# A change to a kernel

A Trainium2 kernel in Tile. Each change is traced through the code before it is run; then its result is given, and at the end why.

## The inputs

From the reference program:

~~~python
D_MODEL = 2048
BATCH = 1
SEQ = 256
DEPTH = 1
MEM_LEN = 256
XA_HEADS = 4
XA_HEAD_DIM = D_MODEL // XA_HEADS
MIX_WIDTH = D_MODEL
POOL_WIDTH = MIX_WIDTH // 2
POOL_WINDOWS = (2, 4, 8, 16)
POOL_GROUP = POOL_WIDTH // len(POOL_WINDOWS)
DN_HEAD_DIM = 128
DN_WIDTH = MIX_WIDTH - POOL_WIDTH
DN_HEADS = DN_WIDTH // DN_HEAD_DIM
DN_CONV = 4
DN_CHUNK = 64
IN_WIDTH = POOL_WIDTH + 4 * DN_WIDTH + 2 * DN_HEADS
D_FF = 256 * ((8 * D_MODEL // 3 + 255) // 256)
FFN_CONV = 3
EPS = 1e-6
kernel_name = "hybrid_pool_deltanet_memxattn_convglu"
_drawn_inputs = setup_inputs
def setup_inputs(seed: int = 0) -> dict:
    key = jax.random.key(seed)
    ks = jax.random.split(key, 32)
    f32 = jnp.float32
    def nrm(i, shape, scale):
        return jax.random.normal(ks[i], shape, f32) * scale
    def gain(i, shape):
        return 1.0 + 0.02 * jax.random.normal(ks[i], shape, f32)
    dt = jnp.exp(jax.random.uniform(ks[7], (DEPTH, DN_HEADS), f32) * (math.log(0.1) - math.log(0.001)) + math.log(0.001))
    return {
        "x": nrm(0, (BATCH, SEQ, D_MODEL), 1.0),
        "mem": nrm(1, (BATCH, MEM_LEN, D_MODEL), 1.0),
        "mix_norm_g": gain(2, (DEPTH, D_MODEL)),
        "w_in": nrm(3, (DEPTH, D_MODEL, IN_WIDTH), D_MODEL ** -0.5),
        "w_pool": nrm(4, (DEPTH, len(POOL_WINDOWS), POOL_GROUP, POOL_GROUP), POOL_GROUP ** -0.5),
        "pool_scale": gain(5, (DEPTH, POOL_WIDTH)),
        "dn_conv_w": nrm(6, (DEPTH, DN_CONV, 3 * DN_WIDTH), DN_CONV ** -0.5),
        "dn_a_log": jnp.log(jax.random.uniform(ks[8], (DEPTH, DN_HEADS), f32, 1.0, 16.0)),
        "dn_dt_bias": dt + jnp.log(-jnp.expm1(-dt)),
        "dn_norm_g": gain(9, (DEPTH, DN_HEAD_DIM)),
        "w_mix_out": nrm(10, (DEPTH, MIX_WIDTH, D_MODEL), MIX_WIDTH ** -0.5),
        "xa_norm_g": gain(11, (DEPTH, D_MODEL)),
        "mem_norm_g": gain(12, (D_MODEL,)),
        "w_xq": nrm(13, (DEPTH, D_MODEL, D_MODEL), D_MODEL ** -0.5),
        "w_xkv": nrm(14, (DEPTH, D_MODEL, 2 * D_MODEL), D_MODEL ** -0.5),
        "w_xo": nrm(15, (DEPTH, D_MODEL, D_MODEL), D_MODEL ** -0.5),
        "ffn_norm_g": gain(16, (DEPTH, D_MODEL)),
        "w_gate": nrm(17, (DEPTH, D_MODEL, D_FF), D_MODEL ** -0.5),
        "w_up": nrm(18, (DEPTH, D_MODEL, D_FF), D_MODEL ** -0.5),
        "ffn_conv_w": nrm(19, (DEPTH, FFN_CONV, D_FF), FFN_CONV ** -0.5),
        "ffn_conv_b": nrm(20, (DEPTH, D_FF), 0.01),
        "w_down": nrm(21, (DEPTH, D_FF, D_MODEL), D_FF ** -0.5),
        "final_norm_g": gain(22, (D_MODEL,)),
    }
def setup_inputs(seed=0):
    import zlib
    import numpy as np
    out = dict(_drawn_inputs(seed))
    spreads = {}
    factors = {'mix_norm_g': 3.383,
     'pool_scale': 5.008,
     'dn_norm_g': 6.902,
     'xa_norm_g': 8.0,
     'mem_norm_g': 8.0,
     'ffn_norm_g': 14.463,
     'ffn_conv_b': 39.477,
     'final_norm_g': 7.99}
    for name, (base, spread) in spreads.items():
        noise = np.random.default_rng([zlib.crc32(name.encode()), seed]).standard_normal(out[name].shape)
        drawn = base * np.exp(spread * noise) if base else spread * noise
        out[name] = __import__('jax').numpy.asarray(drawn.astype(out[name].dtype))
    for name, factor in factors.items():
        out[name] = (out[name] * factor).astype(out[name].dtype)
    return out
~~~

## The kernel

This version passes the check below. Parts that the changes do not touch are left out, as marked.

~~~python
from contextlib import ExitStack
import numpy as np
import concourse.bacc as bacc
import concourse.bass as bass
import concourse.tile as tile
from concourse import mybir
from concourse.bass_utils import run_bass_kernel_spmd
F32 = mybir.dt.float32
F32R = mybir.dt.float32r
AF = mybir.ActivationFunctionType
ALU = mybir.AluOpType
AX = mybir.AxisListType
P = 128
D = 2048
T = 256
M = 256
KT = D // P
HEADS = 8
NFF = 44
EPS = 1e-6
PRM = {}
_n = 0
# ... lines 23 to 26 left out
NPRM = _n
CST = {}
# ... lines 29 to 32 left out
NCST = _n
def hybrid_trunk(ctx, tc, a, out):
    nc = tc.nc
    act, dve, pool, pe = nc.scalar, nc.vector, nc.gpsimd, nc.tensor
    per = ctx.enter_context(tc.tile_pool(name="per", bufs=1))
    pre = ExitStack()
    psg = pre.enter_context(tc.tile_pool(name="psg", bufs=3, space=bass.MemoryType.PSUM))
    psd = pre.enter_context(tc.tile_pool(name="psd", bufs=4, space=bass.MemoryType.PSUM))
    pss = pre.enter_context(tc.tile_pool(name="pss", bufs=1, space=bass.MemoryType.PSUM))
    st = pre.enter_context(tc.tile_pool(name="st", bufs=1, side="right"))
    small = [pss, "s", 1]
    def big(name, shape, dt):
        return per.tile(shape, dt, name=name, tag="big", bufs=3)
    def ev(name, n=T):
        return per.tile([P, n], F32, name=name, tag="ev", bufs=4)
    lanes = {}
    def job(lane, gen):
        lanes.setdefault(lane, []).append(gen)
    def advance(lane):
        while lanes.get(lane):
            try:
                next(lanes[lane][0])
                return
            except StopIteration:
                lanes[lane].pop(0)
    def pump(anchor):
        for lane in list(lanes):
            if lanes[lane]:
                with tc.issue_after(anchor.ins):
                    advance(lane)
    def drain(lane):
        while lanes.get(lane):
            advance(lane)
    prm = per.tile([P, NPRM], F32, name="prm")
    cst = per.tile([P, NCST], F32, name="cst")
    def pv(k, i=None, j=None):
        s, e = PRM[k]
        if i is None:
            return prm[:, s:e]
        return prm[:, s + i:s + (i + 1 if j is None else j)]
    def cv(k):
        s, e = CST[k]
        return cst[:, s:e]
    def split(hi, lo, src):
        act.copy(hi, src)
        return dve.tensor_tensor(lo, src, hi.bitcast(F32), ALU.subtract)
    def split_scaled(hi, lo, src, g):
        act.activation(hi, src, AF.Copy, scale=g)
        dve.scalar_tensor_tensor(lo, src, g, hi.bitcast(F32), ALU.mult, ALU.subtract)
    def load_raw(src, shape, name):
        r = st.tile(shape, F32, name=name, tag="raw", bufs=3)
        nc.sync.dma_start(r, src)
        return r
    last_split = [None]
    def wsplit(raw, n, name):
        shape = [P, n, raw.shape[2]]
        out_ = []
        for g in range(0, raw.shape[1], n):
            m = min(n, raw.shape[1] - g)
            hi = st.tile(shape, F32R, name=name + "h", tag="whi", bufs=4)
            lo = st.tile(shape, F32R, name=name + "l", tag="wlo", bufs=4)
            last_split[0] = split(hi[:, :m], lo[:, :m], raw[:, g:g + m])
            out_.append((hi, lo))
        return out_
    def unit(src, name, raw=None):
        if raw is None:
            raw = load_raw(src, [P, src.shape[1], P], name)
        gr = wsplit(raw, 8, name)
        return lambda k: (gr[k // 8][0][:, k % 8, :], gr[k // 8][1][:, k % 8, :])
    def gemm_part(ps, u, src, k0, n, tot):
        i = None
        for k in range(n):
            kk = k0 + k
            h, l = u(k)
            xt = src(kk)
            full = xt.rearrange("p s t -> p (s t)")
            if kk == tot - 1:
                pe.matmul(ps[:, T:], l, xt[:, 0, :], start=False, stop=False)
                i = pe.matmul(ps, h, full, start=False, stop=True)
            else:
                pe.matmul(ps, h, full, start=kk == 0, stop=False)
                i = pe.matmul(ps[:, T:], l, xt[:, 0, :], start=False, stop=False)
            if kk % 16 in (4, 9, 15):
                pump(i)
    def gemm(units, src, nks, name):
        ps = psg.tile([P, 512], F32, name=name, tag="g")
        k0 = 0
        for u, nk in zip(units, nks):
            gemm_part(ps, u, src, k0, nk, sum(nks))
            k0 += nk
        return ps
    def evac(ps, name):
        c = ev(name + "c")
        act.copy(c, ps[:, T:])
        o = ev(name + "m")
        dve.tensor_tensor(o, ps[:, :T], c, ALU.add)
        return o
    def colsum(ps, sqs):
        for t in range(2):
            for n, sq in enumerate(sqs):
                pe.matmul(ps[:, t:t + 1], sq[:, t * P:(t + 1) * P], cv("ones")[:, :1],
                          start=n == 0, stop=n == len(sqs) - 1)
    def rfinish(sums, r, rb, name):
        ms = per.tile([P, 2], F32, name=name + "ms")
# ... lines 137 to 144 left out
        pb = small[0].tile([P, 512], F32, name=name + "pb", tag=small[1], bufs=small[2])
        pe.matmul(pb[:, :T], cv("ones"), dg, start=True, stop=True)
        act.copy(rb, pb[:, :T])
    def rtiles(name, bcast=True):
        r = per.tile([P, 2], F32, name=name + "r")
        return r, per.tile([P, T], F32, name=name + "rb", tag="rb", bufs=2) if bcast else None
    def rnorm(sqs, name, bcast=True):
        r, rb = rtiles(name, bcast)
        def run():
            yield
            ps = small[0].tile([P, 512], F32, name=name + "ps", tag=small[1], bufs=small[2])
            colsum(ps, sqs)
            yield from rfinish(ps[:, :2], r, rb, name)
        return r, rb, run()
    with tc.tile_pool(name="dn", bufs=1, reuse_waits="tile") as dn:
        nc.sync.dma_start(prm, a["prm"])
        hT = big("hT", [P, KT, 2, T], F32R)
        xraw = [st.tile([P, 8, T], F32, name="xraw", tag="raw", bufs=3) for _ in range(2)]
        w0 = st.tile([P, KT, P], F32, name="w0", tag="raw", bufs=3)
        ba = dn.tile([P, KT, 16], F32, name="ba", tag="sq", bufs=1)
        def ld(dst, src, lo, hi):
            nc.sync.dma_start(dst[:, lo:hi], src[:, lo:hi])
# ... lines 167 to 175 left out
        xss = dn.tile([P, 4, T], F32, name="xss", tag="u4", bufs=2)
        bah = dn.tile([P, KT, 16], F32R, name="bah", tag="C", bufs=2)
        bal = dn.tile([P, KT, 16], F32R, name="bal", tag="C", bufs=2)
        hsrc = lambda k: hT[:, k]
        bps = psg.tile([P, 512], F32, name="bps", tag="g")
        ps0 = psg.tile([P, 512], F32, name="in_k", tag="g")
        u0 = [None, None]
        def first(ps, kt, h, l):
            full = hT[:, kt].rearrange("p s t -> p (s t)")
            if kt == KT - 1:
                pe.matmul(ps[:, T:], l, hT[:, kt, 0, :], start=False, stop=False)
                pe.matmul(ps, h, full, start=False, stop=True)
            else:
                pe.matmul(ps, h, full, start=kt == 0, stop=False)
                pe.matmul(ps[:, T:], l, hT[:, kt, 0, :], start=False, stop=False)
        for c in range(4):
# ... lines 192 to 197 left out
            if c == 0:
                pool.tensor_tensor(xss, xc, xc, ALU.mult)
            else:
                pool.tensor_tensor(xsq[:, c * 4:c * 4 + 4], xc, xc, ALU.mult)
                pool.tensor_tensor(xss, xss, xsq[:, c * 4:c * 4 + 4], ALU.add)
            if c % 2 == 1:
                g = c // 2
                hi = st.tile([P, 8, P], F32R, name="w0h", tag="whi", bufs=4)
                lo = st.tile([P, 8, P], F32R, name="w0l", tag="wlo", bufs=4)
# ... lines 207 to 211 left out
        xsum = ev("xsum")
        nc.sync.dma_start(cst, a["cst"])
        rx, rxb, rxrun = rnorm([xsum], "rx")
        sm = lambda name: dn.tile([P, HEADS, 2], F32, name=name)
        beta, sbA, rsA, sbeA, negA = (sm(n) for n in ("beta", "sbA", "rsA", "sbeA", "negA"))
        fl = lambda t: t.rearrange("p h t -> p (h t)")
        eg = dn.tile([P, 2, HEADS, 2], F32, name="eg")
        egc, egs = eg[:, 0], eg[:, 1]
        Dm = [dn.tile([P, 4, P], F32, name=f"Dm{p}") for p in range(4)]
        last_exp = [None]
        def decays():
            bc = dn.tile([16, T], F32, name="bc", tag="xp", bufs=3)
# ... lines 224 to 226 left out
            lps = pss.tile([P, 512], F32, name="lps", tag="s")
            for t in range(2):
                pe.transpose(lps[:, t * 16:(t + 1) * 16], bc[:, t * P:(t + 1) * P], cv("ident")[0:16, 0:16])
            lg = dn.tile([P, 2, 16], F32, name="lg")
# ... lines 231 to 238 left out
            alog = lg[:, :, 8:16].rearrange("p t h -> p h t")
            act.activation(beta, blog, AF.Exp, scale=-1.0)
            dve.tensor_scalar(beta, beta, 1.0, None, ALU.add)
            dve.reciprocal(beta, beta)
            ea = dn.tile([P, 8], F32, name="ea")
# ... lines 244 to 262 left out
            mgr = dn.tile([P, P], F32R, name="mgr", tag="ktok", bufs=1)
# ... lines 264 to 266 left out
            gps = pss.tile([P, 512], F32, name="gps", tag="s")
# ... lines 268 to 271 left out
            for q in range(4):
                gm = dn.tile([P, 4, P], F32, name="gm", tag="sq", bufs=1)
                for i in range(4):
                    dve.tensor_scalar(gm[:, i, :], cv("mle"), ggf[:, q * 4 + i:q * 4 + i + 1], None, ALU.mult)
                gh, gl = (dn.tile([P, 4, P], F32R, name=n, tag="C", bufs=2) for n in ("gh", "gl"))
# ... lines 277 to 279 left out
                dps = psd.tile([P, 512], F32, name="dps", tag="d")
                pe.matmul(dps, mgr, gh.rearrange("p i c -> p (i c)"), start=True, stop=False)
                pe.matmul(dps, mgr, gl.rearrange("p i c -> p (i c)"), start=False, stop=True)
                last_exp[0] = act.activation(Dm[q], dps.rearrange("p (i c) -> p i c", i=4), AF.Exp)
                pool.tensor_tensor(Dm[q], Dm[q], cv("mle").unsqueeze(1).to_broadcast([P, 4, P]), ALU.mult)
        job("dn", decays())
        lvl = cv("lvl").rearrange("p (l c) -> p l c", l=2)
        Yall = dn.tile([P, 16, P], F32, name="Yall")
        Y = [Yall[:, 4 * p:4 * p + 4] for p in range(4)]
        pool.memset(Yall, 0.0)
        kall = dn.tile([P, HEADS, T], F32, name="kall")
        pt = lambda name: psd.tile([P, 4, P], F32, name=name, tag="d")
        st4 = lambda name, tag=None, bufs=1: dn.tile([P, 4, P], F32, name=name, tag=tag or name, bufs=bufs)
        sm4 = lambda name: dn.tile([P, 4], F32, name=name, tag=name, bufs=2)
        junk = lambda: dn.tile([P, P], F32, name="junk", tag="vse", bufs=1)
        def conv_feature(ps, comp, h, dst, name):
            m = evac(ps, name)
            xp = dn.tile([P, T + 3], F32, name=name + "xp", tag="xp", bufs=3)
            pool.memset(xp[:, 0:3], 0.0)
            pool.tensor_tensor(xp[:, 3:], m, rxb, ALU.mult)
            base = (comp * HEADS + h) * 4
            act.activation(dst, xp[:, 0:T], AF.Copy, scale=pv("dn_conv", base))
            for k in range(1, 4):
                dve.scalar_tensor_tensor(dst, xp[:, k:k + T], pv("dn_conv", base + k), dst, ALU.mult, ALU.add)
        U = []
        def key_pair(p):
            if p % 2 == 0:
                U.append(dn.tile([P, 8, P], F32, name="U", tag="u4", bufs=2))
# ... lines 308 to 322 left out
            for j in range(4):
                act.activation(junk(), ktp[:, j], AF.Square, accum_out=kn[:, j:j + 1])
            c = slice(4 * p, 4 * p + 4)
            dve.tensor_scalar(kn, kn, EPS, None, ALU.add)
            sb = fl(sbA)[:, c]
            dve.reciprocal(sb, kn)
            dve.tensor_tensor(sb, sb, fl(beta)[:, c], ALU.mult)
            for j in range(4):
                dve.scalar_tensor_tensor(u4[:, j], raw[:, j], sb[:, j:j + 1], Dm[p][:, j], ALU.mult, ALU.mult)
            pool.tensor_tensor(fl(rsA)[:, c], kn, cv("half")[:, 8:12], ALU.pow)
            dve.tensor_tensor(fl(sbeA)[:, c], sb, fl(egs)[:, c], ALU.mult)
            yield
        scr = ctx.enter_context(tc.tile_pool(name="scr", bufs=1, space=bass.MemoryType.DRAM))
        inv_done = [False] * 4
        def inverses():
            us = scr.tile([P, 16, P], F32, name="us")
            for g in range(2):
                nc.sync.dma_start(us[:, g * 8:(g + 1) * 8, :], U[g])
            W = dn.tile([P, 16, 16], F32, name="W", tag="vse", bufs=1)
            for b in range(8):
                sl = slice(16 * b, 16 * b + 16)
                nc.sync.dma_start(W[sl], us[sl, :, sl].rearrange("r m c -> m r c"))
            V = dn.tile([P, 16, 16], F32, name="V", tag="ktok", bufs=1)
            pool.memset(V, 0.0)
            pool.memset(V.rearrange("p r c -> p (r c)")[:, ::17], 1.0)
            for j in range(15):
                n, w = j + 1, 15 - j
                tmp = dn.tile([P, n, w], F32, name="tmp", tag="Zc", bufs=1)
# ... lines 351 to 353 left out
            vs_ = scr.tile([P, 16, 16], F32, name="vscr")
            nc.sync.dma_start(vs_, V)
            for b in range(8):
                sl = slice(16 * b, 16 * b + 16)
                nc.sync.dma_start(Yall[sl, :, sl], vs_[sl].rearrange("m r c -> r m c"))
            for _ in range(20):
                yield
            for p in range(4):
                u4 = U[p // 2][:, (p % 2) * 4:(p % 2) * 4 + 4]
                for l in range(2):
                    C = st4("C", "C", 2)
                    pool.tensor_tensor(C, u4, lvl[:, l].unsqueeze(1).to_broadcast([P, 4, P]), ALU.mult)
                    Z = st4("Z", "sq")
                    dve.transpose(Z.rearrange("p j c -> p (j c)"), Y[p].rearrange("p j c -> p (j c)"))
# ... lines 368 to 385 left out
                Zc = dn.tile([P, 4, 64], F32, name="Zc", tag="Zc", bufs=1)
                act.copy(Zc[0:64], zp[0:64, :, 0:64])
                yield
                qp = psd.tile([P, 4, 64], F32, name="qp6", tag="d")
# ... lines 390 to 393 left out
                pp_ = psd.tile([P, 4, 64], F32, name="pp6", tag="d")
                for j in range(4):
                    pe.matmul(pp_[0:64, j], Zc[64:128, j], Y[p][64:128, j, 64:128], start=True, stop=True)
                act.activation(Y[p][0:64, :, 64:128], pp_[0:64], AF.Copy, scale=-1.0)
                inv_done[p] = True
        def delta_pair(p, q2, v2, z2):
            hs = (2 * p, 2 * p + 1)
            c = slice(4 * p, 4 * p + 4)
            sb, rs, sbe, neg, ec = (fl(t)[:, c] for t in (sbA, rsA, sbeA, negA, egc))
            kp = kall[:, 2 * p:2 * p + 2, :]
            def more(n):
                if p == 3:
                    for _ in range(n):
                        yield
# ... lines 408 to 418 left out
            dve.tensor_scalar(qn, qn, float(P), float(P) * EPS, ALU.mult, ALU.add)
            pool.tensor_tensor(sq_, qn, cv("half")[:, :4], ALU.pow)
            raw = pt("raw_kq")
            for j in range(4):
# ... lines 423 to 429 left out
            R = st4("R")
            for j in range(4):
                act.activation(R[:, j], vps[:, j], AF.Copy, scale=rs[:, j:j + 1])
            kps = psd.tile([P, 512], F32, name="kps", tag="d")
            for i in range(2):
                pe.transpose(kps[:, i * P:(i + 1) * P], kp[:, i, 0:P], cv("ident"))
            kt_ = dn.tile([P, 2, P], F32, name="ktok", tag="ktok", bufs=1)
# ... lines 437 to 442 left out
            wps = psd.tile([P, 2, P], F32, name="wps", tag="d")
# ... lines 444 to 446 left out
            vse = dn.tile([P, 2, P], F32, name="vse", tag="vse", bufs=1)
            for i in range(2):
                act.activation(vse[:, i], wps[:, i], AF.Copy, scale=sbe[:, 2 * i:2 * i + 1])
            for i in range(2):
                dve.tensor_scalar(vs[:, 2 * i], wps[:, i], sb[:, 2 * i:2 * i + 1], None, ALU.mult)
            yield
            yield
            sps = psd.tile([P, 2, P], F32, name="sps", tag="d")
            for i in range(2):
                pe.matmul(sps[:, i], kt_[:, i], vse[:, i], start=True, stop=True)
            S = dn.tile([P, 2, P], F32, name="S", tag="vse", bufs=1)
# ... lines 458 to 460 left out
            cps = psd.tile([P, 2, 2, P], F32, name="cps", tag="d")
            for i in range(2):
                for s_, t_ in enumerate((kp, q2)):
                    pe.matmul(cps[:, s_, i], t_[:, i, P:], S[:, i], start=True, stop=True)
            qse = dn.tile([P, 2, P], F32, name="qse", tag="ktok", bufs=1)
            for i in range(2):
                j = 2 * i + 1
                dve.scalar_tensor_tensor(R[:, j], cps[:, 0, i], neg[:, j:j + 1], R[:, j], ALU.mult, ALU.add)
                act.activation(qse[:, i], cps[:, 1, i], AF.Copy, scale=ec[:, j:j + 1])
            yield
            yield
            yield from more(2)
            w1 = psd.tile([P, 2, P], F32, name="w1", tag="d")
# ... lines 474 to 493 left out
            dve.tensor_scalar(f1, f1, 1.0 / P, EPS, ALU.mult, ALU.add)
            pool.tensor_tensor(f2, f1, cv("half")[:, :4], ALU.pow)
            dve.tensor_tensor(f2, f2, sq_, ALU.mult)
            for j in range(4):
# ... lines 498 to 509 left out
        def pool_out(n, mx, wp):
            for _ in range(6 + n):
                yield
            for o_ in range(2):
                wu = lambda k: (wp[:, 0, k, o_ * P:(o_ + 1) * P], wp[:, 1, k, o_ * P:(o_ + 1) * P])
                ps = psd.tile([P, 512], F32, name="pool", tag="d")
                gemm_part(ps, wu, lambda k: mx[k], 0, 2, 2)
                f = n * 2 + o_
                c = ev("pc")
                act.activation(c, ps[:, T:], AF.Copy, scale=pv("pool_scale", f))
                yt = ev("py")
                dve.scalar_tensor_tensor(yt, ps[:, :T], pv("pool_scale", f), c, ALU.mult, ALU.add)
                split(yT[:, f, 0, :], yT[:, f, 1, :], yt)
        def pool_group(n):
            wpr = load_raw(a["w_pool"][n], [P, 2, 256], "wp")
            wp = dn.tile([P, 2, 2, 256], F32R, name="wp", tag="u4", bufs=2)
            split(wp[:, 0], wp[:, 1], wpr)
            mx = [dn.tile([P, 2, T], F32R, name="mx", tag="C", bufs=2) for _ in range(2)]
            for c in range(2):
                f = n * 2 + c
                ps = gemm([unit(a["w_in"][f], "wi")], hsrc, [KT], "in_u")
                m = evac(ps, "u")
                A = dn.tile([P, T + 16], F32, name="pA", tag="xp", bufs=3)
                pool.memset(A[:, 0:16], 0.0)
                pool.tensor_tensor(A[:, 16:], m, rxb, ALU.mult)
                src = A
                for l in range(n + 1):
                    s = 1 << l
                    lo = 2 * s - 1
                    B = dn.tile([P, T + 16], F32, name="pB", tag="xp", bufs=3)
                    pool.tensor_tensor(B[:, lo:], src[:, lo:], src[:, lo - s:T + 16 - s], ALU.add)
                    src = B
                w = 2 << n
                mt = ev("mt")
                dve.scalar_tensor_tensor(mt, src[:, 16:], 1.0 / w, A[:, 16:], ALU.mult, ALU.subtract)
                m16 = dn.tile([P, 16], F32, name="m16", tag="m16", bufs=1)
                dve.tensor_tensor(m16, src[:, 16:32], cv("inv")[:, n * 16:(n + 1) * 16], ALU.mult)
                dve.tensor_tensor(mt[:, 0:16], m16, A[:, 16:32], ALU.subtract)
                split(mx[c][:, 0, :], mx[c][:, 1, :], mt)
            job("pool", pool_out(n, mx, wp))
        rm, rmb = rtiles("rm")
        mbox = []
        def memory():
            mT = big("mT", [P, KT, 2, T], F32R)
            mbox.append(mT)
            msum = dn.tile([P, 2], F32, name="msum")
            for c in range(2):
# ... lines 557 to 559 left out
                for k in range(8):
                    kt = c * 8 + k
                    split_scaled(mT[:, kt, 0, :], mT[:, kt, 1, :], raw[:, k, :], pv("mem_g", kt))
                    if k % 2 == 1:
                        act.activation(raw[:, k - 1:k + 1], raw[:, k - 1:k + 1], AF.Square)
                        yield
                        for j in ((1,) if k == 1 else (k - 1, k)):
                            pool.tensor_tensor(raw[:, 0], raw[:, 0], raw[:, j], ALU.add)
                        yield
                yield
                ps = pss.tile([P, 512], F32, name="mps", tag="s")
                colsum(ps, [raw[:, 0, :]])
                if c == 0:
                    dve.tensor_copy(msum, ps[:, :2])
                else:
                    dve.tensor_tensor(msum, ps[:, :2], msum, ALU.add)
            yield from rfinish(msum, rm, rmb, "rm")
        for h in range(HEADS):
            ps = ps0 if h == 0 else gemm([unit(a["w_in"][16 + h], "wi")], hsrc, [KT], "in_k")
            if h > 1:
                conv_feature(ps, 1, h, kall[:, h, :], "ck")
# ... lines 581 to 587 left out
        for p in range(4):
            q2, v2, z2 = (dn.tile([P, 2, T], F32, name=n, tag=n, bufs=b) for n, b in (("q2", 2), ("v2", 1), ("z2", 2)))
            for nm, fb, comp, dst in (("q", 8, 0, q2), ("v", 24, 2, v2)):
                for i in range(2):
                    h = 2 * p + i
                    ps = gemm([unit(a["w_in"][fb + h], "wi")], hsrc, [KT], "in_" + nm)
                    conv_feature(ps, comp, h, dst[:, i, :], "c" + nm)
            for i in range(2):
                ps = gemm([unit(a["w_in"][32 + 2 * p + i], "wi")], hsrc, [KT], "in_z")
                m = evac(ps, "z")
                pool.tensor_tensor(z2[:, i, :], m, rxb, ALU.mult)
            if yT is None:
                yT = big("yT", [P, KT, 2, T], F32R)
            job("dp", delta_pair(p, q2, v2, z2))
            if p == 1:
# ... lines 603 to 606 left out
        KV = big("KV", [P, 2, 16, T], F32)
        Kt = KV[:, 0]
        Vt = KV[:, 1].rearrange("p a b -> p (a b)").rearrange("p (m d) -> p m d", m=2)
        for f in range(16):
            ps = gemm([unit(a["w_k"][f], "wk")], lambda k: mT[:, k], [KT], "kk")
            if f == 0:
                drain("mem")
            m = evac(ps, "k")
            pool.tensor_tensor(Kt[:, f, :], m, rmb, ALU.mult)
        for n in range(4):
            pvs = [psd.tile([P, 512], F32, name="pvs", tag="d") for _ in range(2)]
            for kg in range(4):
                raw = load_raw(a["w_v"][n, kg], [P, 4, 512], "wv")
                gr = wsplit(raw, 2, "wv")
                for k in range(4):
                    kt = kg * 4 + k
                    h, l = gr[k // 2][0][:, k % 2, :], gr[k // 2][1][:, k % 2, :]
                    for m_ in range(2):
                        s = slice(m_ * P, (m_ + 1) * P)
                        pe.matmul(pvs[m_], mT[:, kt, 0, s], h, start=kt == 0, stop=False)
                        pe.matmul(pvs[m_], mT[:, kt, 0, s], l, start=False, stop=False)
                        i = pe.matmul(pvs[m_], mT[:, kt, 1, s], h, start=False, stop=kt == KT - 1)
                    if kt % 2 == 1:
                        pump(i)
            for m_ in range(2):
                act.activation(Vt[:, m_, n * 512:(n + 1) * 512], pvs[m_], AF.Copy, scale=rm[:, m_:m_ + 1])
        drain("dn")
        drain("dp")
        drain("pool")
    xp_ = ctx.enter_context(tc.tile_pool(name="xres", bufs=1, reuse_waits="tile"))
    xres = xp_.tile([P, KT, T], F32, name="xres")
    for c in range(2):
        nc.sync.dma_start(xres[:, c * 8:(c + 1) * 8, :], a["xT"][c])
    def residual(ps, f, sqa, name):
        dve.tensor_tensor(xres[:, f, :], ps[:, :T], xres[:, f, :], ALU.add)
        dve.tensor_tensor(xres[:, f, :], ps[:, T:], xres[:, f, :], ALU.add)
        if f == 0:
            act.activation(sqa, xres[:, f, :], AF.Square)
            return
        s = ev(name + "s")
        act.activation(s, xres[:, f, :], AF.Square)
        pool.tensor_tensor(sqa, sqa, s, ALU.add)
    def ssum(name, n=1):
        return [xp_.tile([P, T], F32, name=f"{name}{i}", tag=f"ssum{i}", bufs=1) for i in range(n)]
    sq2 = ssum("sq2")
    h2T = big("h2T", [P, KT, 2, T], F32R)
    for f in range(16):
        ps = gemm([unit(a["w_mix"][f], "wm")], lambda k: yT[:, k], [KT], "mix")
        residual(ps, f, sq2[0], "mix")
        split_scaled(h2T[:, f, 0, :], h2T[:, f, 1, :], xres[:, f, :], pv("xa_g", f))
    r2, _, r2run = rnorm(sq2, "r2", False)
    job("r", r2run)
    hc = [None]
    hps = []
    def stationary(f):
        j = f // 4
        if f == 0:
            hps.append(big("hP", [P, 2, KT, T], F32R))
            hps.append(big("hS", [P, 2, 4, 4, 2 * P], F32R))
        hP, hS = hps
        if f % 4 == 0:
            hc[0] = hq.tile([P, 4, T], F32, name="hc", tag="hc", bufs=2)
        h = hc[0]
        act.activation(h[:, f % 4, :], xres[:, f, :], AF.Copy, scale=pv("ffn_g", f))
        if f % 4 != 3:
            return
        split(hP[:, 0, 4 * j:4 * j + 4], hP[:, 1, 4 * j:4 * j + 4], h)
        a11, a12, a21, a22 = (h[:, k:k + 2, t * P:(t + 1) * P] for t in range(2) for k in (0, 2))
        ss = hq.tile([P, 4, 2, P], F32, name="ss", tag="ss", bufs=1)
        s5, s6, s7, s3 = (ss[:, w] for w in range(4))
        pool.tensor_tensor(s5, a21, a22, ALU.subtract)
        dve.tensor_tensor(s7, a11, a21, ALU.subtract)
        pool.tensor_tensor(s6, a11, s5, ALU.subtract)
        dve.tensor_tensor(s3, a12, s6, ALU.subtract)
        fl4 = ss.rearrange("p w k t -> p w (k t)")
        split(hS[:, 0, j], hS[:, 1, j], fl4)
    oT = big("oT", [P, KT, 2, T], F32R)
    with tc.tile_pool(name="xa", bufs=1, reuse_waits="tile") as xa:
        sc = xa.tile([P, 2], F32, name="sc")
        nsc = xa.tile([P, 2], F32, name="nsc")
        def attend(h, qh, ql):
            kf = Kt[:, h * 4:h * 4 + 4, :]
            kh, kl = (xa.tile([P, 4, M], F32R, name=n, tag=n, bufs=1) for n in ("kh", "kl"))
            split(kh, kl, kf)
            yield
            sps = psd.tile([P, 2, M], F32, name="scps", tag="d")
            for t in range(2):
                s = slice(t * P, (t + 1) * P)
                for d in range(4):
                    pe.matmul(sps[:, t], qh[:, d, s], kh[:, d, :], start=d == 0, stop=False)
                    pe.matmul(sps[:, t], qh[:, d, s], kl[:, d, :], start=False, stop=False)
                    pe.matmul(sps[:, t], ql[:, d, s], kh[:, d, :], start=False, stop=d == 3)
            mxs = xa.tile([P, 2], F32, name="mxs", tag="mxs", bufs=2)
            dve.tensor_reduce(mxs, sps, AX.X, ALU.max)
            nb = xa.tile([P, 2], F32, name="nb", tag="nb", bufs=2)
            dve.tensor_tensor(nb, mxs, nsc, ALU.mult)
            e = xa.tile([P, 2, M], F32, name="e", tag="e", bufs=1)
            sums = xa.tile([P, 2], F32, name="sums", tag="sums", bufs=2)
            for t in range(2):
                act.activation(e[:, t], sps[:, t], AF.Exp, bias=nb[:, t:t + 1], scale=sc[:, t:t + 1],
                               accum_out=sums[:, t:t + 1])
            rsum = xa.tile([P, 2], F32, name="rsum", tag="rsum", bufs=2)
# ... lines 709 to 711 left out
            vh, vl = (xa.tile([P, 2, 512], F32R, name=n, tag=n, bufs=1) for n in ("vh", "vl"))
# ... lines 713 to 715 left out
            tps = psd.tile([P, 2, T], F32, name="tps", tag="d")
# ... lines 717 to 719 left out
            ph, pl = (xa.tile([P, 2, T], F32R, name=n, tag=n, bufs=1) for n in ("ph", "pl"))
            split(ph, pl, tps)
            yield
            for d2 in range(2):
                ops = psd.tile([P, 2, T], F32, name="ops2", tag="d")
                for d in range(2):
                    c = slice((d2 * 2 + d) * P, (d2 * 2 + d + 1) * P)
                    for m_ in range(2):
                        pe.matmul(ops[:, d], vh[:, m_, c], ph[:, m_, :], start=m_ == 0, stop=False)
# ... lines 729 to 733 left out
        for h in range(4):
            qh, ql = (xa.tile([P, 4, T], F32R, name=n, tag=n, bufs=2) for n in ("qh", "ql"))
            for d in range(4):
                ps = gemm([unit(a["w_xq"][h * 4 + d], "wq")], lambda k: h2T[:, k], [KT], "xq")
                m = evac(ps, "q")
                split(qh[:, d, :], ql[:, d, :], m)
                if h == 0 and d == 0:
                    drain("r")
                    dve.tensor_scalar(sc, r2, 512 ** -0.5, None, ALU.mult)
# ... lines 743 to 747 left out
        for f in range(3):
            u = unit(a["w_xo"][f], "wo")
            ps = psg.tile([P, 512], F32, name="xo", tag="g")
            head.append((u, ps))
            gemm_part(ps, u, osrc, 0, 12, KT)
        drain("xa")
        for f in range(3):
            u, ps = head[f]
            gemm_part(ps, lambda k: u(k + 12), osrc, 12, 4, KT)
            residual(ps, f, sq3[0], "xo")
    hq = pre.enter_context(tc.tile_pool(name="hq", bufs=1, reuse_waits="tile"))
    for f in range(3):
        stationary(f)
    for f in range(3, 16):
        ps = gemm([unit(a["w_xo"][f], "wo")], osrc, [KT], "xo")
        residual(ps, f, sq3[0], "xo")
        stationary(f)
    r3, _, r3run = rnorm(sq3, "r3", False)
    job("r", r3run)
    NB = NFF // 4
    hP, hS = hps
    pre.close()
    pm = ctx.enter_context(tc.tile_pool(name="pm", bufs=1, space=bass.MemoryType.PSUM, reuse_waits="tile"))
    small[:] = [pm, "t", 2]
    fp = ctx.enter_context(tc.tile_pool(name="ff", bufs=1, reuse_waits="tile"))
    ring = big("ring", [P, 8, 1024], F32)
    xspill = scr.tile([2, P, D], F32, name="xspill")
    aspill = scr.tile([NB, P, 4, T], F32, name="aspill")
    bank = lambda name: pm.tile([P, 512], F32, name=name, tag="m", bufs=6)
    turn = lambda name: pm.tile([P, 2, T], F32, name=name, tag="t", bufs=2)
    half = lambda t: slice(t * P, (t + 1) * P)
    def plain(t, k):
        return lambda j, i: (hP[:, 0, 4 * j + k + i, half(t)], hP[:, 1, 4 * j + k + i, half(t)])
    def mixed(w):
        return lambda j, i: (hS[:, 0, j, w, half(i)], hS[:, 1, j, w, half(i)])
    A11, A12, A21, A22 = (plain(t, k) for t in range(2) for k in (0, 2))
    S5, S6, S7, S3 = (mixed(w) for w in range(4))
    def product(ps, stat, j, w, first=False, last=False):
        for i in range(2):
            xh, xl = stat(j, i)
            wh, wl = w[0][:, i], w[1][:, i]
            pe.matmul(ps, xh, wh, start=first and i == 0, stop=False, skip_group_check=True)
            pe.matmul(ps, xh, wl, start=False, stop=False, skip_group_check=True)
            m = pe.matmul(ps, xl, wh, start=False, stop=last and i == 1, skip_group_check=True)
        pump(m)
    head_b = NB - 3
    acts = {}
    def rows_of_x():
        for q in range(8):
            t, n = q % 2, q // 2
            yield
            tp = pm.tile([P, 512], F32, name="xtp", tag="t", bufs=2)
            for i in range(4):
                pe.transpose(tp[:, half(i)], xres[:, 4 * n + i, half(t)], cv("ident"))
            xt = fp.tile([P, 512], F32, name="xt", tag="sg", bufs=2)
            act.copy(xt, tp)
            nc.sync.dma_start(xspill[t, :, n * 512:(n + 1) * 512], xt)
            yield
    def convolve(b, cg, cu):
        if b == head_b:
            ac = acts[b] = fp.tile([P, 4, 2, T], F32R, name="ac", tag="ac", bufs=1)
        else:
            af = acts[b] = fp.tile([P, 4, T], F32, name="af", tag="af", bufs=2)
        for p in range(2):
            yield
            gt, ut = turn("gt"), turn("ut")
            for ps, src in ((gt, cg), (ut, cu)):
                for i in range(2):
                    for t in range(2):
                        pe.transpose(ps[:, i, half(t)], src[t][:, half(2 * p + i)], cv("ident"))
            yield
            sg = fp.tile([P, 2, T], F32, name="sg", tag="sg", bufs=2)
            for i in range(2):
                f = 4 * b + 2 * p + i
                act.activation(sg[:, i], gt[:, i], AF.Identity, bias=pv("ffn_cb", f), scale=pv("ffn_cw", 3 * f + 2))
                for s in (1, 2):
                    dve.scalar_tensor_tensor(sg[:, i, s:], gt[:, i, :T - s], pv("ffn_cw", 3 * f + 2 - s), sg[:, i, s:],
                                             ALU.mult, ALU.add)
                yield
            act.activation(sg, sg, AF.Silu)
            yield
            s = slice(2 * p, 2 * p + 2)
            if b == head_b:
                dve.tensor_tensor(sg, ut, sg, ALU.mult)
                yield
                split(ac[:, s, 0], ac[:, s, 1], sg)
            else:
                dve.tensor_tensor(af[:, s], ut, sg, ALU.mult)
            yield
        if b < head_b:
            nc.sync.dma_start(aspill[b], af)
    raw = lambda b, j, w: fp.tile([P, 2, 512], F32, name="wr", tag="wr", bufs=6)
    def load(b, j, w):
        r = raw(b, j, w)
        nc.sync.dma_start(r, a["w_gu"][b, j, :, w])
        return r
    def parts(src):
        h = fp.tile([P, 2, 512], F32R, name="wh", tag="wh", bufs=5)
        l = fp.tile([P, 2, 512], F32R, name="wl", tag="wl", bufs=5)
        act.copy(h, src)
        dve.tensor_tensor(l, src, h.bitcast(F32), ALU.subtract)
        return h, l
    slot = [0]
    def sumtile():
        slot[0] += 1
        return ring[:, slot[0] % 8].rearrange("p (i c) -> p i c", i=2)
    def results():
        return [fp.tile([P, 512], F32, name=n, tag=n, bufs=1) for n in ("c11", "c12", "c21", "c22", "q1", "u2")]
    job("xr", rows_of_x())
    c11, c12, c21, c22, q1, u2 = results()
    JS, JP = (0,), (1, 2, 3)
    for b in range(NB):
        b1, b3, b5, b6, b7 = (bank(n) for n in ("b1", "b3", "b5", "b6", "b7"))
        t2s, b21s = {}, {}
        for j in JS:
            f_, l_ = j == JS[0], j == JS[-1]
            b11, b22, b12 = load(b, j, 0), load(b, j, 2), load(b, j, 1)
            product(b1, A11, j, parts(b11), first=f_)
            product(b3, S3, j, parts(b22), first=f_)
            t1, t2, t3 = sumtile(), sumtile(), sumtile()
            dve.tensor_tensor(t1, b11, b12, ALU.add)
            product(b5, S5, j, parts(t1), first=f_, last=l_)
            dve.tensor_tensor(t2, t1, b22, ALU.add)
            product(b6, S6, j, parts(t2), first=f_, last=l_)
            dve.tensor_tensor(t3, b12, b22, ALU.add)
            product(b7, S7, j, parts(t3), first=f_)
            t2s[j] = t2
            b21s[j] = load(b, j, 3)
        if b == 0:
# ... lines 877 to 884 left out
        for j in JP:
# ... lines 886 to 897 left out
            product(b7, A22, j, w)
        act.activation(c22, c22, AF.Copy, scale=r3[:, 1:2])
        act.activation(q1, q1, AF.Copy, scale=r3[:, 0:1])
        act.activation(u2, u2, AF.Copy, scale=r3[:, 1:2])
        dve.scalar_tensor_tensor(c12, b3, r3[:, 0:1], q1, ALU.mult, ALU.add)
        dve.scalar_tensor_tensor(c22, b2, r3[:, 1:2], c22, ALU.mult, ALU.add)
        for j in JS:
# ... lines 905 to 907 left out
            product(b7, A22, j, parts(t2s[j]), last=l_)
        act.activation(c11, b1, AF.Copy, scale=r3[:, 0:1])
        dve.scalar_tensor_tensor(c21, b7, r3[:, 1:2], u2, ALU.mult, ALU.subtract)
        job("cv", convolve(b, (c11, c21), (c12, c22)))
    drain("xr")
    arow = big("arow", [P, head_b, 4, T], F32)
    for b in range(head_b):
        nc.sync.dma_start(arow[:, b], aspill[b])
        acts[b] = arow[:, b]
    aring = big("aring", [P, 4, 4, 2, T], F32R)
    fin = big("fin", [P, 3, D], F32)
    for t in range(2):
        nc.sync.dma_start(fin[:, t], xspill[t])
    nc.sync.dma_start(fin[:, 2], a["fin_row"])
    acc = {}
    def accs(n):
        for t in range(2):
            acc[t, n] = bank("acc") if n < 3 else pm.tile([P, 512], F32, name="acc", tag="t", bufs=2)
    accs(0)
    accs(1)
    blocks = [head_b, head_b + 1, *range(head_b), NB - 1]
    order = [b * 4 + i for b in blocks for i in range(4)]
    def both(n):
        b = blocks[n]
        s = aring[:, n % 4]
        split(s[:, :, 0], s[:, :, 1], acts[b])
        acts[b] = s
    def down(k, t, n, w, first, last):
        ah, al = (acts[k // 4][:, k % 4, s, half(t)] for s in range(2))
        wh, wl = (x[:, n % 2] for x in w)
        pe.matmul(acc[t, n], ah, wh, start=first, stop=False)
        pe.matmul(acc[t, n], ah, wl, start=False, stop=False)
        return pe.matmul(acc[t, n], al, wh, start=False, stop=last)
    def rows(k, c):
        rw = fp.tile([P, 2, 512], F32, name="wd", tag="wr", bufs=6)
        nc.sync.dma_start(rw, a["w_down"][k, :, c])
        return parts(rw)
    both(1)
    steps = [(k, c) for c in range(2) for k in order[:4]] + [(k, c) for k in order[4:-2] for c in range(2)]
    for m, (k, c) in enumerate(steps):
        if m == 4:
            drain("cv")
            accs(2)
            accs(3)
        n = blocks.index(k // 4)
        if k % 4 == 2 and c == 0 and 0 < n < NB - 1:
            both(n + 1)
        w = rows(k, c)
        for t in range(2):
            for n in (2 * c, 2 * c + 1):
                i = down(k, t, n, w, k == order[0], False)
            pump(i)
    late = [(k, [rows(k, c) for c in range(2)]) for k in order[-2:]]
    fs = xp_.tile([P, 16], F32, name="fs")
    ssq, msf, rf = fs[:, 0:8].rearrange("p (t n) -> p t n", t=2), fs[:, 8:10], fs[:, 10:12]
    for t in range(2):
        for n in range(4):
            for k, w in late:
                down(k, t, n, w[n // 2], False, k == order[-1])
            c = slice(n * 512, (n + 1) * 512)
            dve.tensor_tensor(fin[:, t, c], acc[t, n], fin[:, t, c], ALU.add)
            junk = fp.tile([P, 512], F32, name="fj", tag="sg", bufs=2)
            act.activation(junk, fin[:, t, c], AF.Square, accum_out=ssq[:, t, n:n + 1])
            if n < 3:
                pool.tensor_tensor(fin[:, t, c], fin[:, t, c], fin[:, 2, c], ALU.mult)
        dve.tensor_reduce(msf[:, t:t + 1], ssq[:, t], AX.X, ALU.add)
        dve.tensor_scalar(msf[:, t:t + 1], msf[:, t:t + 1], 1.0 / D, EPS, ALU.mult, ALU.add)
        pool.tensor_tensor(rf[:, t:t + 1], msf[:, t:t + 1], cv("half")[:, :1], ALU.pow)
        c = slice(3 * 512, D)
        dve.scalar_tensor_tensor(fin[:, t, c], fin[:, t, c], rf[:, t:t + 1], fin[:, 2, c], ALU.mult, ALU.mult)
        nc.sync.dma_start(out[t, :, c], fin[:, t, c])
        c = slice(0, 512)
        act.activation(fin[:, t, c], fin[:, t, c], AF.Copy, scale=rf[:, t:t + 1])
        nc.scalar.dma_start(out[t, :, c], fin[:, t, c])
        c = slice(512, 1536)
        dve.tensor_scalar(fin[:, t, c], fin[:, t, c], rf[:, t:t + 1], None, ALU.mult)
        nc.sync.dma_start(out[t, :, c], fin[:, t, c])
def _constants():
    i = np.arange(P)
    r, c = i[:, None], i[None, :]
    blocks = np.zeros((P, NCST), np.float32)
    def put(k, v):
        s, e = CST[k]
        blocks[:, s:e] = v
    put("ident", r == c)
    put("ones", 1.0)
    put("mle", r <= c)
    put("mgt", r > c)
    lv = []
    for s in (16, 32):
        lv.append((r // (2 * s) == c // (2 * s)) & (r // s % 2 == 0) & (c // s % 2 == 1))
    put("lvl", np.concatenate(lv, 1))
    inv = np.concatenate([1.0 / np.minimum(np.arange(1, 17), w) for w in (2, 4, 8, 16)])
    put("inv", inv[None, :])
    put("half", np.array([-0.5] * 8 + [0.5] * 8)[None, :])
    return blocks
def _layout(inp):
    g = {k: np.asarray(v) for k, v in inp.items()}
    c = np.ascontiguousarray
    feat = lambda w: c(w.reshape(KT, P, -1, P).transpose(2, 1, 0, 3))
    w_in = g["w_in"][0]
    xkv = g["w_xkv"][0]
# ... lines 1010 to 1020 left out
    tok = lambda v: c(v[0].T.reshape(2, 8, P, 256).transpose(0, 2, 1, 3))
    return {
        "xT": tok(g["x"]),
        "memT": tok(g["mem"]),
        "prm": c(prm),
        "cst": _constants(),
        "ba": c(w_in[:, 5120:].reshape(KT, P, 16).transpose(1, 0, 2)),
        "w_in": feat(w_in[:, :5120]),
        "w_pool": c(g["w_pool"][0].reshape(4, 2, P, 256).transpose(0, 2, 1, 3)),
# ... lines 1030 to 1035 left out
        "w_down": c(g["w_down"][0].reshape(NFF, P, 2, 2, 512)),
        "fin_row": c(np.broadcast_to(g["final_norm_g"].reshape(1, D), (P, D))),
    }
def kernel(**inputs):
    nc = bacc.Bacc("TRN2", target_bir_lowering=False, num_devices=1, dynamic_dma_scratch_size=1024)
    arrays = _layout(inputs)
    a = {k: nc.dram_tensor(f"in_{k}", v.shape, mybir.dt.from_np(v.dtype), kind="ExternalInput").ap()
         for k, v in arrays.items()}
    out = nc.dram_tensor("out_0_dram", (2, P, D), F32, kind="ExternalOutput").ap()
    with tile.TileContext(nc) as tc:
        with ExitStack() as ctx:
            hybrid_trunk(ctx, tc, a, out)
    r = run_bass_kernel_spmd(nc, [{f"in_{k}": v for k, v in arrays.items()}], core_ids=[0])
    o = r.results[0]["out_0_dram"]
    return np.ascontiguousarray(o.reshape(1, T, D))
~~~

## The check

Each version is built for the chip and then run in the instruction-level simulator with its race detector on. The run must end, and the outputs must be finite and agree with the reference within bounds. A version can fail by a data race, a semaphore race, a deadlock, NaN or inf, wrong values, a read of memory that it has not written, or a refusal by the build. The simulator fills memory that was never written with NaN and refuses most reads of bytes that still belong to an earlier tile. Tile gives a tile its slot at its first write; tiles of one tag take their slots in the order in which the code first writes them, while other ready work may be reordered; a deadlock over slots is found when the kernel is built.

## Change 1, to the kernel above

~~~diff
--- before.py
+++ after.py
@@ -665,11 +665,14 @@
             hps.append(big("hS", [P, 2, 4, 4, 2 * P], F32R))
         hP, hS = hps
         if f % 4 == 0:
-            hc[0] = hq.tile([P, 4, T], F32, name="hc", tag="hc", bufs=2)
+            hc[0] = hq.tile([P, 4, T], F32, name="hc", tag="hc", bufs=1)
         h = hc[0]
         act.activation(h[:, f % 4, :], xres[:, f, :], AF.Copy, scale=pv("ffn_g", f))
-        if f % 4 != 3:
-            return
+        if f % 4 == 3 and f < KT - 1:
+            combine(j)
+    def combine(j):
+        hP, hS = hps
+        h = hc[0]
         split(hP[:, 0, 4 * j:4 * j + 4], hP[:, 1, 4 * j:4 * j + 4], h)
         a11, a12, a21, a22 = (h[:, k:k + 2, t * P:(t + 1) * P] for t in range(2) for k in (0, 2))
         ss = hq.tile([P, 4, 2, P], F32, name="ss", tag="ss", bufs=1)
@@ -755,7 +758,7 @@
             u, ps = head[f]
             gemm_part(ps, lambda k: u(k + 12), osrc, 12, 4, KT)
             residual(ps, f, sq3[0], "xo")
-    hq = pre.enter_context(tc.tile_pool(name="hq", bufs=1, reuse_waits="tile"))
+    hq = ctx.enter_context(tc.tile_pool(name="hq", bufs=1, reuse_waits="tile"))
     for f in range(3):
         stationary(f)
     for f in range(3, 16):
@@ -791,12 +794,13 @@
             m = pe.matmul(ps, xl, wh, start=False, stop=last and i == 1, skip_group_check=True)
         pump(m)
     head_b = NB - 3
+    acb = fp.tile([P, 4, 2, T], F32R, name="acb")
     acts = {}
     def rows_of_x():
         for q in range(8):
             t, n = q % 2, q // 2
             yield
-            tp = pm.tile([P, 512], F32, name="xtp", tag="t", bufs=2)
+            tp = (turn("xtp") if q else turn0).rearrange("p i t -> p (i t)")
             for i in range(4):
                 pe.transpose(tp[:, half(i)], xres[:, 4 * n + i, half(t)], cv("ident"))
             xt = fp.tile([P, 512], F32, name="xt", tag="sg", bufs=2)
@@ -805,9 +809,9 @@
             yield
     def convolve(b, cg, cu):
         if b == head_b:
-            ac = acts[b] = fp.tile([P, 4, 2, T], F32R, name="ac", tag="ac", bufs=1)
+            ac = acts[b] = acb
         else:
-            af = acts[b] = fp.tile([P, 4, T], F32, name="af", tag="af", bufs=2)
+            af = acts[b] = ring[:, 4 + b % 2].rearrange("p (i t) -> p i t", i=4)
         for p in range(2):
             yield
             gt, ut = turn("gt"), turn("ut")
@@ -850,9 +854,10 @@
     slot = [0]
     def sumtile():
         slot[0] += 1
-        return ring[:, slot[0] % 8].rearrange("p (i c) -> p i c", i=2)
+        return ring[:, slot[0] % 4].rearrange("p (i c) -> p i c", i=2)
     def results():
         return [fp.tile([P, 512], F32, name=n, tag=n, bufs=1) for n in ("c11", "c12", "c21", "c22", "q1", "u2")]
+    turn0 = turn("xt0")
     job("xr", rows_of_x())
     c11, c12, c21, c22, q1, u2 = results()
     JS, JP = (0,), (1, 2, 3)
@@ -864,6 +869,8 @@
             b11, b22, b12 = load(b, j, 0), load(b, j, 2), load(b, j, 1)
             product(b1, A11, j, parts(b11), first=f_)
             product(b3, S3, j, parts(b22), first=f_)
+            if b == 0:
+                combine(3)
             t1, t2, t3 = sumtile(), sumtile(), sumtile()
             dve.tensor_tensor(t1, b11, b12, ALU.add)
             product(b5, S5, j, parts(t1), first=f_, last=l_)
@@ -968,20 +975,17 @@
             dve.tensor_tensor(fin[:, t, c], acc[t, n], fin[:, t, c], ALU.add)
             junk = fp.tile([P, 512], F32, name="fj", tag="sg", bufs=2)
             act.activation(junk, fin[:, t, c], AF.Square, accum_out=ssq[:, t, n:n + 1])
-            if n < 3:
-                pool.tensor_tensor(fin[:, t, c], fin[:, t, c], fin[:, 2, c], ALU.mult)
+            dve.tensor_tensor(fin[:, t, c], fin[:, t, c], fin[:, 2, c], ALU.mult)
         dve.tensor_reduce(msf[:, t:t + 1], ssq[:, t], AX.X, ALU.add)
         dve.tensor_scalar(msf[:, t:t + 1], msf[:, t:t + 1], 1.0 / D, EPS, ALU.mult, ALU.add)
         pool.tensor_tensor(rf[:, t:t + 1], msf[:, t:t + 1], cv("half")[:, :1], ALU.pow)
-        c = slice(3 * 512, D)
-        dve.scalar_tensor_tensor(fin[:, t, c], fin[:, t, c], rf[:, t:t + 1], fin[:, 2, c], ALU.mult, ALU.mult)
-        nc.sync.dma_start(out[t, :, c], fin[:, t, c])
-        c = slice(0, 512)
-        act.activation(fin[:, t, c], fin[:, t, c], AF.Copy, scale=rf[:, t:t + 1])
-        nc.scalar.dma_start(out[t, :, c], fin[:, t, c])
-        c = slice(512, 1536)
-        dve.tensor_scalar(fin[:, t, c], fin[:, t, c], rf[:, t:t + 1], None, ALU.mult)
-        nc.sync.dma_start(out[t, :, c], fin[:, t, c])
+        for h, q in enumerate((nc.scalar, nc.sync)):
+            c = slice(h * 1024, (h + 1) * 1024)
+            if h == 0:
+                act.activation(fin[:, t, c], fin[:, t, c], AF.Copy, scale=rf[:, t:t + 1])
+            else:
+                dve.tensor_scalar(fin[:, t, c], fin[:, t, c], rf[:, t:t + 1], None, ALU.mult)
+            q.dma_start(out[t, :, c], fin[:, t, c])
 def _constants():
     i = np.arange(P)
     r, c = i[:, None], i[None, :]
~~~

### Trace

1. The diff, hunk by hunk.
- `hc` goes from 2 buffers to 1. The tail of `stationary` becomes `combine(j)`, which is skipped for f=15.
- Pool `hq` moves from `pre` to `ctx`, so it outlives `pre.close()`.
- `acb` is a new tile of `ff`. `rows_of_x` takes `turn0` or `turn("xtp")`, flattened, from PSUM tag "t".
- In `convolve`, `ac` becomes `acb`, and `af` becomes the view `ring[:, 4 + b % 2]` in place of tag "af" (2 buffers).
- `sumtile` rotates over 4 rows of `ring` instead of 8. `turn0 = turn("xt0")` is created before the job.
- `combine(3)` runs in block 0 after the `b3` product.
- In the tail, the gain multiply moves from Pool to Vector for n < 3, so that Vector now does it for all n. The scaled output becomes two 1024-column halves, one on each of two DMA queues.

2. `hc` with one buffer. Group 0 is written at f=0..3 and read in `combine(0)` at f=3. Group 1 is first written at f=4, after those reads in code. Group 3 is written at f=12..15 and no later group exists, so it survives until `combine(3)`. No later request needs its slot.

3. Is `hP`/`hS` row j=3 read before `combine(3)` writes it? `JS = (0,)`, so the block-0 products ahead of the call, `product(b1, A11, j, ...)` and `product(b3, S3, j, ...)`, read only j=0. `JP = (1, 2, 3)` comes after. `S5`, `S6` and `S7` at j=0 were filled by `combine(0)`. The names `hP, hS` and `h` are rebound inside `combine`, and `j` is its argument. Written in time.

4. Pool order. `pre` holds three PSUM pools and `st`, which is on `side="right"`. `hq` sits on the left after `xp_`, and closing `pre` removes nothing beneath it. The left stack becomes per, xres, hq, ff.

5. Space in bytes for the last phase.
- Before, `ff` held wr 6×4096 = 24576, wh 20480, wl 20480, sg 4096, results 12288, ac 8192 and af 8192, total 98304.
- After, `ff` loses af and is 90112. `hq` adds hc 4096 and ss 4096, total 98304.
- The sum beside the unchanged pools is equal. While `st` is open, `hq` shrinks from 12288 to 8192. The last-phase total equals the passing one, so no new space refusal arises.

6. `turn0` has shape [P, 2, 256]; flattened to 512 columns it is one 2 KiB bank. Its first write is the transpose of q=0, in the same place in the lane as before, and for q>0 a fresh tile is taken. The copy `act.copy(xt, tp)` sees [P, 512] on both sides. Legal and ordered.

7. Shapes of `af`: `ring[:, 4 + b % 2]` is 1024 floats, rearranged as 4×256. It matches `af[:, s]` against `ut` [P, 2, 256] and matches `aspill[b]`. Rows 4 and 5 never meet sum rows 0..3. Reusing row 4 at b=2 after the spill DMA of b=0 is an ordinary write-after-read on a tracked tile.

8. Do four sum rows suffice? In block 0, t1, t2 and t3 take rows 1, 2 and 3. `t2s[0]` (row 2) is read at the block's end. Any sums drawn in the `JP` loop would be in the omitted lines 886 to 897. Three or more draws there would reach row 2 before that read. The printed code does not settle this, so it carries no weight.

9. How long does `ring` now live? `head_b = NB - 3 = 8`. Blocks 0..7 spill `af` to DRAM, and `acts[b]` is later replaced by `arow[:, b]`. Block 8 is `acb`. Blocks 9 and 10 are not spilled: `acts[9]` stays `ring[:, 5]` and `acts[10]` stays `ring[:, 4]`. Their readers are the `split(..., acts[b])` lines in `both`. `blocks = [8, 9, 0..7, 10]`, so `both(1)` reads ring row 5 and `both(10)` reads ring row 4. The last reader of `ring` is therefore `both(10)`, deep in the `w_down` loop. Formerly, separate "af" tiles carried these values, and `ring` ended with the last sum of block 10.

10. What else needs tag "big", with 3 slots? In the product phase the three are `hP`, `hS` and `ring`. After the loop, the first writes in code order are:
- `nc.sync.dma_start(arow[:, b], aspill[b])`, so `arow`;
- `nc.sync.dma_start(fin[:, t], xspill[t])`, so `fin`;
- `both(1)`, whose split writes `aring[:, 1]`, so `aring`.

`aring` is created before `fin`, but a slot is given at first write, so `fin` precedes it. `hP` and `hS` end with the products of block 10, and their two slots go to `arow` and `fin`. `aring` needs a third.

11. Who can free that third slot?
- `ring` is released only after `both(10)` has read row 4. `both(10)` writes `aring[:, 2]` in the same split, and it follows `aring`'s own first write.
- `arow` is released after `both(9)` has read block 7. That call writes `aring[:, 1]`.
- `fin` lives to the output DMAs.

Every candidate is held by an instruction that needs `aring` or the accumulation fed by it. Even `both(1)` cannot start, since it needs the slot of the tile it reads.

12. Could another order escape? If `aring` took the second slot, `fin` would wait for `ring` or `arow`, which `both` could free. That needs `aring` first written before `fin`, and the order of first writes within a tag is fixed by the code. Reordering other ready work, such as the `cv` lane or the `w_down` loads, frees nothing, because the releases depend on the split reads themselves.

13. The tail. `fin[:, 2]` is only read. The Square reads each slice before Vector multiplies it, and both are tracked accesses to one tile. The halves 0..1023 and 1024..2047 are all gain-multiplied and then scaled by `rf`. The operands are SBUF fp32. The arithmetic equals the old one.

14. Weighing. The omitted `JP` lines leave wrong values possible at the 4-row rotation, but the slot cycle among `ring`, `arow`, `fin` and `aring` follows from printed lines, holds on every schedule, and would be found when slots are assigned, before any value is computed. The forecast is a deadlock over the "big" slots, found at build.

Verdict before the run: it deadlocks (chance of passing: 4 in 100).

### Result

The version deadlocked.

~~~text
DeadlockException: Deadlock detected!
Tile aring_11681 (needed by I-11690, InstTensorCopy from kernel.py::77) is waiting for a slot of tag 'big' of pool 'per' (bufs=3); all of that tag's slots are held by arow_11672, fin_11682, ring_7666.
Tile wh_11972 (needed by I-11974, InstTensorCopy from kernel.py::851) is waiting for a slot of tag 'wh' (without tag= or offset=, a tile's tag is its name) of pool 'ff' (bufs=5); all of that tag's slots are held by wh_11880, wh_11898, wh_11916, wh_11934, wh_11954.
Tile wd_12078 (needed by I-12079, InstDMACopy from kernel.py::950) is waiting for a slot of tag 'wr' of pool 'ff' (bufs=6); all of that tag's slots are held by wd_11970, wd_11988, wd_12006, wd_12024, wd_12042, wd_12060.
If the tiles on a line above must be live at the same time, raise bufs= for their tag or give some of them another tag.
  line 1049, in kernel: with tile.TileContext(nc) as tc:
~~~

## Trying a fix

Steps 9 to 11 found it: `aring_11681` lacks a "big" slot beside `arow_11672`, `fin_11682` and `ring_7666`. Blocks 9 and 10 must leave `ring`; after `combine(3)` the 4096-byte slots "hc" and "ss" of `hq` stand idle and fit them.

~~~diff
--- before.py
+++ after.py
@@ -811,6 +811,8 @@
         if b == head_b:
             ac = acts[b] = acb
+        elif b < head_b:
+            af = acts[b] = ring[:, 4 + b % 2].rearrange("p (i t) -> p i t", i=4)
         else:
-            af = acts[b] = ring[:, 4 + b % 2].rearrange("p (i t) -> p i t", i=4)
+            af = acts[b] = hq.tile([P, 4, T], F32, name="af", tag="hc" if b % 2 else "ss", bufs=1)
         for p in range(2):
             yield
~~~

`ring` then ends with the sums of block 10 and the spill of block 7, so its slot can go to `aring` without `both`. No byte is added: each `af` fills a 4096-byte slot whose earlier tile was last read in block 0. The waits on "wh" and "wr" should clear with the cycle. The remaining risk is the four-row rotation of `sumtile`, which rests on left-out lines that likely draw no further sums. Chance of passing: 88 in 100.

The patched version passed the check.

The pass shows that `ring` now gives up its slot without waiting for `aring`: the build completes and the values agree. It was not run on a chip. The patch cures the cycle and adds no wait on `fin`. It gives up the `ring` rows for blocks 9 and 10 only; by the code, placing every `af` in "hc" and "ss" would be another mend. So would a first write of `aring` ahead of `fin`, as step 12 argues, so the word "must" in the try was too strong. The try's view of `sumtile` guessed at left-out lines; no run tested the rotation alone.

## Why change 1 failed

The deciding rule comes from the check's description: a tile takes its slot at its first write, and tiles of one tag are first written in code order. So `fin` goes ahead of `aring` although it is made later. In the passing kernel, tag "af" with two buffers in pool `ff` held the last blocks, so `ring` ended with its last sum and `aring` could follow it.

On a chip. The build stops while the instructions are being ordered, so no program exists and nothing reaches a chip.

The trace in hindsight. The forecast was right, and steps 9 to 11 decided it. Step 13 says that the arithmetic equals the old one, which holds only up to rounding: columns 1536 to 2047 were scaled by `rf` before the gain multiply and now after it. Step 8 rested on left-out lines. The patched version leaves the four-row rotation alone and passes, so the doubt is settled for the simulator. The patched version likewise keeps `combine(3)`, `turn0`, the `ring` rows for blocks 0 to 7 and the two output halves.

To carry over. When a value moves from its own tag into a view of another tile, find that tile's new last reader and list the first writes of its tag in code order up to that reader; if every slot of the tag is then held by a tile whose last use waits, directly or through other work, for the tile still without a slot, the build deadlocks.
